# A change to a kernel

A Trainium2 kernel in raw Bass. Each change is traced through the code before it is run; then its result is given, and at the end why.

## The inputs

From the reference program:

~~~python
D_MODEL = 1024
BATCH = 1
SEQ = 256
DEPTH = 2
GRID_W = 64
N_Q_HEADS = 8
N_KV_HEADS = 2
HEAD_DIM = 64
Q_BLOCK = 128
ROPE_THETA = 10000.0
ATTN_WIDTH = N_Q_HEADS * HEAD_DIM
KV_WIDTH = N_KV_HEADS * HEAD_DIM
SGU_GROUPS = 8
SGU_WIDTH = 512
SGU_GROUP_DIM = SGU_WIDTH // SGU_GROUPS
SGU_CHUNK = 128
Q_END = ATTN_WIDTH
K_END = Q_END + KV_WIDTH
V_END = K_END + KV_WIDTH
Z_END = V_END + 2 * SGU_WIDTH
GA_END = Z_END + D_MODEL
IN_COLS = GA_END + D_MODEL
N_EXPERTS = 64
TOP_K = 8
N_GROUPS = 8
TOPK_GROUPS = 4
EXPERT_FF = 256
SHARED_FF = 256
ROUTED_SCALE = 2.5
MOE_BLOCK = 128
ALPHA = (2 * DEPTH) ** 0.25
BETA = (8 * DEPTH) ** -0.25
CTX_LEN = 256
N_MIXERS = 2
N_ATT = (DEPTH + 1) // 2
N_RWKV = DEPTH // 2
ATT_Q_HEADS = D_MODEL // HEAD_DIM
ATT_KV_HEADS = ATT_Q_HEADS // 4
ATT_GROUP = ATT_Q_HEADS // ATT_KV_HEADS
WINDOW = 128
BLOCK = 128
ROPE_BASE = 10000.0
RWKV_HEADS = D_MODEL // HEAD_DIM
DECAY_LORA = 64
ICLR_LORA = 64
GATE_LORA = 128
D_FF = 4 * D_MODEL
def setup_inputs(seed=0):
    out = dict(first_inputs(seed))
    for name, value in second_inputs(seed + 1).items():
        if name != "x":
            out[name + "_2"] = value
    return out
def setup_inputs(seed=0):
    import zlib
    import numpy as np
    out = dict(_drawn_inputs(seed))
    spreads = {}
    factors = {'q_scale': 8.0,
     'k_scale': 8.0,
     'sgu_ln_g': 8.0,
     'sgu_ln_b': 8.0,
     'b_spatial': 8.0,
     'w_branch_a': 2.785,
     'att_q_gain_2': 8.0,
     'att_k_gain_2': 8.0,
     'att_sink_2': 8.0,
     'rwkv_w1_2': 5.009,
     'rwkv_w2_2': 4.826,
     'rwkv_gn_g_2': 2.769,
     'rwkv_gn_b_2': 28.036}
    for name, (base, spread) in spreads.items():
        noise = np.random.default_rng([zlib.crc32(name.encode()), seed]).standard_normal(out[name].shape)
        drawn = base * np.exp(spread * noise) if base else spread * noise
        out[name] = jnp.asarray(drawn.astype(out[name].dtype))
    for name, factor in factors.items():
        out[name] = (out[name] * factor).astype(out[name].dtype)
    return out
~~~

## The kernel

This version passes the check below. Parts that the changes do not touch are left out, as marked.

~~~python
import math
from contextlib import ExitStack
import numpy as np
import concourse.bass as bass
from concourse import mybir
from concourse.alu_op_type import AluOpType as ALU
ACT = mybir.ActivationFunctionType
F32 = mybir.dt.float32
F32R = mybir.dt.float32r
AX = mybir.AxisListType.X
ALPHA = 4.0 ** 0.25
NRING = 5
# ... lines 13 to 18 left out
class Values:
# ... lines 20 to 23 left out
    def last(self, *keys):
# ... lines 25 to 27 left out
        self.sem, self.at, self.n = sem, at, 0
    def __call__(self, key=None, by=1):
# ... lines 30 to 37 left out
class Banks:
    def __init__(self, tiles):
        self.tiles, self.of = tiles, {}
        self.restart()
    def restart(self):
        self.freed, self.turn, self.among = [() for _ in self.tiles], 0, range(8)
    def take(self, key, *freed):
        i = self.among[self.turn % len(self.among)]
        self.turn += 1
        return self.hold(i, key, *freed)
    def hold(self, i, key, *freed):
        old, self.freed[i], self.of[key] = self.freed[i], freed, self.tiles[i]
        return self.tiles[i], old
class Slots:
    def __init__(self, tiles, places, landed):
        self.places, self.tiles, self.landed, self.of, self.at = places, tiles, landed, {}, {}
# ... lines 54 to 56 left out
    def take(self, key, used):
        i = self.turn % self.size
        self.turn = i + 1
        old, self.used[i], self.of[key], self.at[key] = self.used[i], used, self.tiles[i], self.places[i]
        return i, self.tiles[i], old
# ... lines 62 to 73 left out
    def act(self, out, in_, func, key=None, bias=0.0, scale=1.0, accum=None):
        more = {} if accum is None else {"accum_out": accum}
        self.e.wait_ge(*self.done.now())
        self.e.activation(out, in_, func, bias=bias, scale=scale, **more).then_inc(*self.done(key))
    def cp(self, out, in_, key=None):
        self.act(out, in_, ACT.Copy, key)
    def fma(self, out, in_, scale, bias, key=None):
        self.act(out, in_, ACT.Identity, key, bias=bias, scale=scale)
# ... lines 82 to 84 left out
    def tt(self, out, a, b, op, key=None):
        self.e.wait_ge(*self.done.now())
        self.e.tensor_tensor(out, a, b, op).then_inc(*self.done(key))
    def stt(self, out, a, s, b, op0, op1, key=None):
        self.e.wait_ge(*self.done.now())
        self.e.scalar_tensor_tensor(out, a, s, b, op0, op1).then_inc(*self.done(key))
    def ts(self, out, a, s1, s2, op0, op1, key=None):
        more = (s1, None, op0) if op1 is None else (s1, s2, op0, op1)
        self.e.wait_ge(*self.done.now())
        self.e.tensor_scalar(out, a, *more).then_inc(*self.done(key))
    def fma(self, out, in_, scale, bias, key=None):
        self.ts(out, in_, scale, bias, ALU.mult, ALU.add, key)
    def red(self, out, a, op, key=None):
        self.e.wait_ge(*self.done.now())
        self.e.tensor_reduce(out, a, AX, op).then_inc(*self.done(key))
    def rcp(self, out, a, key=None):
        self.e.wait_ge(*self.done.now())
        self.e.reciprocal(out, a).then_inc(*self.done(key))
    def cp(self, out, a, key=None):
        self.e.wait_ge(*self.done.now())
        self.e.tensor_copy(out, a).then_inc(*self.done(key))
    def ms(self, out, value, key=None):
        self.e.wait_ge(*self.done.now())
        self.e.memset(out, value).then_inc(*self.done(key))
    def top8(self, out, a, key=None):
        self.e.wait_ge(*self.done.now())
        self.e.max(out, a).then_inc(*self.done(key))
    def drop8(self, out, vals, a, imm, key=None):
        self.e.wait_ge(*self.done.now())
        self.e.match_replace(out, vals, a, imm).then_inc(*self.done(key))
    def bns(self, out, a, key=None):
        self.e.wait_ge(*self.done.now())
        self.e.bn_stats(out, a).then_inc(*self.done(key))
    def bna(self, out, a, key=None):
        self.e.wait_ge(*self.done.now())
        self.e.bn_aggr(out, a).then_inc(*self.done(key))
    def scan(self, out, a, b, key=None):
# ... lines 122 to 129 left out
def group(pe, out, pairs, start=True, stop=True):
    ins = None
    for i, (a, b) in enumerate(pairs):
        ins = pe.matmul(out, a, b, start=start and i == 0, stop=stop and i == len(pairs) - 1)
    return ins
def program(nc, D, out):
    ctx = ExitStack()
    with ctx:
        def sb(name, n):
            return ctx.enter_context(nc.sbuf_tensor(name, [128, n], F32))
        at = Values()
# ... lines 141 to 144 left out
        with nc.sbuf_tensor("rounded", [128, NROUND], F32R) as rounded:
            pass
        arena = sb("arena", ARENA + NRING * 2048)
        XS = sb("XS", 2048)
        ident = sb("ident", 128)
# ... lines 150 to 164 left out
        psum = Banks([ctx.enter_context(nc.psum_tensor(f"ps{i}", [128, 512], F32)) for i in range(8)])
# ... lines 166 to 168 left out
        made = signal("pe_made")
# ... lines 170 to 177 left out
        tiles = [arena[:, o:o + 2048] for o in place]
# ... lines 179 to 197 left out
        def load(sp, key, used, src, parts=None, also=()):
            i, tile, old = weights.take(key, [used, *also])
# ... lines 200 to 204 left out
            dst = tile[:, 0:src.shape[1]] if parts is None else tile.rearrange("p (a b) -> p a b", a=parts)
            sp.dma_start(dst, src).then_inc(*weights.landed[i](key, 16))
        def freed(pe, old):
            for key in old:
                pe.wait_ge(*at[key])
# ... lines 210 to 224 left out
        def mods(blk, l, *vs):
            return at.last(*[("mod", blk, l, v, 3) for v in vs])
# ... lines 227 to 230 left out
        def pe_pump(pe):
            def opens(n, blk, l, v, q):
                w = weights.of["ada", n].rearrange("p (k c) -> p k c", k=8)
                b, old = psum.take(("ada rows", n), ("ada stage", n))
# ... lines 235 to 241 left out
            def closes(n, blk, l, v, q):
                st = stage[:, n % 2 * 256:n % 2 * 256 + 256]
                b, old = psum.take(("ada turned", n), ("ada out", n))
# ... lines 245 to 248 left out
                else:
                    pe.wait_ge(*at["ident"])
                    for c in range(2):
                        ins = pe.transpose(b[:, c * 128:c * 128 + 128], st[:, c * 128:c * 128 + 128], ident[:, :])
                ins.then_inc(*made(("ada turned", n)))
            return Pump(opens, closes)
        def dve_pump(dve):
            do = VectorSteps(dve, formed)
            def opens(n, blk, l, v, q):
                if n > 1:
                    dve.wait_ge(*at["ada turned", n - 2])
                dve.wait_ge(*at["ada rows", n])
                do.cp(stage[:, n % 2 * 256:n % 2 * 256 + 256], psum.of["ada rows", n][:, 0:256], ("ada stage", n))
            def closes(n, blk, l, v, q):
                b = psum.of["ada turned", n]
                dve.wait_ge(*at["ada turned", n])
# ... lines 265 to 290 left out
        def turned_pe(pe, l, which):
            xk = XS[:, :].rearrange("p (t d k) -> p t k d", t=2, k=8)
            for k2 in range(4):
                b, old = psum.take(("turned", l, which, k2), ("turned out", l, which, 2 * k2 + 1))
                freed(pe, old)
                for kk in range(2):
                    for t in range(2):
                        c = kk * 256 + t * 128
                        ins = pe.transpose(b[:, c:c + 128], xk[:, t, 2 * k2 + kk, :], ident[:, :])
                ins.then_inc(*made(("turned", l, which, k2)))
        def turned_out(eng, do, mine, dst, l, which):
            o = l * 32 + which * 16
            for k in range(8):
                if k // 2 % 2 != mine:
                    continue
                if k % 2 == 0:
                    eng.wait_ge(*at["turned", l, which, k // 2])
                do.fma(dst[:, k * 256:k * 256 + 256], psum.of["turned", l, which, k // 2][:, k % 2 * 256:k % 2 * 256 + 256],
                       mod1[:, o + 8 + k:o + 9 + k], mod1[:, o + k:o + k + 1], ("turned out", l, which, k))
        def turned_done(eng, l, which):
            eng.wait_ge(*at["turned out", l, which, 5])
            eng.wait_ge(*at["turned out", l, which, 7])
# ... lines 313 to 332 left out
        def rope_dve(dve, do, key, src, tmp, nt, nh, gain, cs, sn, swap):
            ss = small[:, 64:64 + nt * nh].rearrange("p (t h) -> p t h", t=nt)
            do.tt(tmp, src, src, ALU.mult)
# ... lines 336 to 338 left out
            do.tt(src, src, bc(ss, 3, 64), ALU.mult)
            do.tt(src, src, bc(gain, 1, nt), ALU.mult)
            for t in range(2):
                s_, t_ = src[:, t], tmp[:, t]
# ... lines 343 to 397 left out
        def attend_pe(pe, pump, H):
            name = H.name
            psum.among = range(6)
            for what, h, g in H.order():
                if what == "scores":
                    nk = 256 * H.spans[h]
                    for t in range(2):
                        b, old = psum.take((name, "s", h, t), (name, "p", h, t))
# ... lines 406 to 408 left out
                        if masked:
                            o = 128 - 128 * t
                            ins = pe.matmul(b[:, o:o + 128], ident[:, :], H.mask[:, t, o:o + 128], start=False, stop=True)
# ... lines 412 to 415 left out
                elif what == "turn":
                    b, old = psum.take((name, "turned", h, g), (name, "turned out", h, g))
                    freed(pe, old)
                    pe.wait_ge(*at[name, "p", h, 1])
                    for c in range(2):
                        for t in range(2):
                            o, kc = c * 256 + t * 128, (2 * g + c) * 128
                            ins = pe.transpose(b[:, o:o + 128], H.weights_of(h, t)[:, kc:kc + 128], ident[:, :])
                    ins.then_inc(*made((name, "turned", h, g)))
                elif what == "values":
# ... lines 426 to 430 left out
                    pe.wait_ge(*at[name, "turned out", h, g])
# ... lines 432 to 438 left out
                elif what == "back":
                    for i in range(2):
                        b, old = psum.take((name, "back", h, i), (name, "back out", h, i))
# ... lines 442 to 444 left out
                        for a in range(2):
                            for t in range(2):
                                o = (2 * i + a) * 128
                                ins = pe.transpose(b[:, a * 256 + t * 128:a * 256 + t * 128 + 128],
                                                   H.O[:, h, t, o:o + 128], ident[:, :])
                        ins.then_inc(*made((name, "back", h, i)))
            psum.among = range(8)
        def attend_out(eng, do, mine, H, what, h, g):
            name = H.name
            if what == "turn":
                ti, before = H.buffer(h, g)
                if ti == mine:
                    if before:
                        eng.wait_ge(*at[name, "values", *before])
                    eng.wait_ge(*at[name, "turned", h, g])
                    do.cp(H.PT[:, ti * 512:ti * 512 + 512], psum.of[name, "turned", h, g][:, 0:512],
                          (name, "turned out", h, g))
# ... lines 462 to 465 left out
        def attend_dve(dve, pump, H):
            do, name = VectorSteps(dve, formed), H.name
            for what, h, g in H.order():
                two = slice(2 * h, 2 * h + 2)
                all_ = slice(16 * h, 16 * h + 16)
# ... lines 471 to 499 left out
        def attend_act(act, H):
            do, name = ScalarSteps(act, acted), H.name
            for what, h, g in H.order():
                if what == "scores":
                    act.wait_ge(*at[name, "max", h])
                    if h > 3:
                        act.wait_ge(*at[name, "turned", h - 4, H.spans[h - 4] - 1])
# ... lines 507 to 510 left out
                elif what == "sinks":
                    all_ = slice(16 * h, 16 * h + 16)
# ... lines 513 to 515 left out
        def ended(eng, name, *others):
            for other in others:
                eng.wait_ge(*at["end", name, other])
# ... lines 519 to 521 left out
        class MixerMemory:
            def __init__(self):
                (self.hT, self.PQ, self.PQt, self.Z, self.GS, self.qT, self.kT, self.oaT, self.obT, self.yT,
# ... lines 525 to 529 left out
                self.Zv = self.Z.rearrange("p (t n) -> p t n", t=2)
# ... lines 531 to 541 left out
        M = MixerMemory()
# ... lines 543 to 548 left out
        def mixer_pool(pool, l):
# ... lines 550 to 554 left out
            for dst, src in ((M.gain, D["qk_gain"][l].partition_broadcast(128)), (M.tabs, D["rope1"]),
# ... lines 556 to 559 left out
                pool.dma_start(dst, src).then_inc(*tables["mixer"](("mixer", l), 16) if dst is M.ws else tables["mixer"](None, 16))
# ... lines 561 to 579 left out
        def mixer_pe(pe, pump, l):
            pump.until(0, l, 0, 1)
            pe.wait_ge(*at["ident"])
# ... lines 583 to 585 left out
            for i in range(7):
                w = weights.of["w_in", l, i].rearrange("p (k c) -> p k c", k=8)
                pe.wait_ge(*at["w_in", l, i])
                for t in range(2):
                    b, old = psum.take(("pz", l, i, t), ("pz out", l, i, t))
# ... lines 591 to 593 left out
            for i in range(7, 15):
                w = weights.of["w_in", l, i].rearrange("p (k c) -> p k c", k=8)
                pe.wait_ge(*at["w_in", l, i])
                for c in range(2):
                    b, old = psum.take(("gates", l, i, c), ("gates out", l, i, c))
# ... lines 599 to 604 left out
            for a in range(3):
                b, old = psum.take(("qkT", l, a), ("qkT out", l, a))
                freed(pe, old)
                for s in range(2):
                    for t in range(2):
                        if a < 2:
                            src = M.q4[:, t, 4 * a + 2 * s:4 * a + 2 * s + 2, :].rearrange("p h d -> p (h d)")
                        else:
                            src = M.TM[:, t * 256 + s * 128:t * 256 + s * 128 + 128]
                        ins = pe.transpose(b[:, s * 256 + t * 128:s * 256 + t * 128 + 128], src, ident[:, :])
# ... lines 615 to 620 left out
            for gg in range(2):
                b, old = psum.take(("sgu", l, gg), ("sgu out", l, gg))
# ... lines 623 to 629 left out
            for a in range(2):
                b, old = psum.take(("obT", l, a), ("obT out", l, a))
                freed(pe, old)
                for s in range(2):
                    for t in range(2):
                        ins = pe.transpose(b[:, s * 256 + t * 128:s * 256 + t * 128 + 128],
                                           M.Zv[:, t, (2 * a + s) * 128:(2 * a + s) * 128 + 128], ident[:, :])
# ... lines 637 to 641 left out
            for hf in range(2):
# ... lines 643 to 646 left out
                for c in range(4):
                    mt = hf * 4 + c
                    b, old = psum.take(("y", l, mt), ("y out", l, mt))
# ... lines 650 to 655 left out
            for i in range(4):
                w = weights.of["w_out", l, i].rearrange("p (k c) -> p k c", k=8)
                pe.wait_ge(*at["w_out", l, i])
                for t in range(2):
                    b, old = psum.take(("mixed", l, i, t), ("mixed out", l, i, t))
# ... lines 661 to 691 left out
        def mixer_dve(dve, pump, l):
# ... lines 693 to 701 left out
            def pairs(v):
                if len(v.shape) == 3:
                    w_ = v.rearrange("p h (j e) -> p h j e", e=2)
                    return w_[:, :, :, 0], w_[:, :, :, 1]
                w_ = v.rearrange("p (j e) -> p j e", e=2)
                return w_[:, :, 0], w_[:, :, 1]
            dve.wait_ge(*at["mixer", l])
            rope_dve(dve, do, ("mixer", l), M.q4, M.t4, 2, 10, M.g3, M.tb[:, 0], M.tb[:, 1], pairs)
# ... lines 710 to 757 left out
            do.stt(M.Z, XS[:, :], ALPHA, M.Z, ALU.mult, ALU.add)
            ln_dve(dve, do, ("mixer", l), M.Z, M.lg, M.lb, XS[:, :])
# ... lines 760 to 829 left out
        def moe_pe(pe, pump, l):
# ... lines 831 to 863 left out
            def down(wd, first, last):
                wv = wd.rearrange("p (j d) -> p j d", j=2)
                for t in range(2):
                    for nh in range(2):
                        for j in range(2):
                            ins = pe.matmul(psum.tiles[ACC + t * 2 + nh][:, :],
                                            E.HX[:, 512 + j * 256 + t * 128:512 + j * 256 + t * 128 + 128],
                                            wv[:, j, nh * 512:nh * 512 + 512], start=first and j == 0, stop=last and j == 1)
# ... lines 872 to 885 left out
            for p, new, Q, ks, n in rounds(l):
# ... lines 887 to 892 left out
                if p >= 0:
                    pe.wait_ge(*at["hp", l, p])
                    for j in range(2):
                        ins = pe.transpose(b[:, j * 128:j * 128 + 128], E.HP[:, j * 128:j * 128 + 128], ident[:, :])
# ... lines 897 to 899 left out
                if new is not None:
                    pe.wait_ge(*at["chosen", l, new // 2])
                    for t in range(2):
                        c = t * 256 + new % 2 * 128
                        ins = pe.transpose(b[:, 256 + t * 128:384 + t * 128], E.SelW[new // 2 % 2][:, c:c + 128], ident[:, :])
                ins.then_inc(*made(("turned back", l, p)))
# ... lines 906 to 948 left out
                def block():
                    for e in (2 * new, 2 * new + 1):
# ... lines 951 to 954 left out
                        b, old = psum.hold(3, ("over turned", l, e), ("over hw", l, e))
# ... lines 956 to 959 left out
                        with pe.If(full):
# ... lines 961 to 964 left out
                            for t in range(2):
                                pe.wait_ge(*at["over h", l, e, t])
                                for j in range(2):
                                    ins = pe.transpose(b[:, j * 256 + t * 128:j * 256 + t * 128 + 128],
                                                       E.HA[:, 512 + t * 256 + j * 128:640 + t * 256 + j * 128], ident[:, :])
                            ins.then_inc(*over_pe(("over turned", l, e)))
# ... lines 971 to 1033 left out
        def moe_dve(dve, pump, l):
# ... lines 1035 to 1048 left out
            for t in range(2):
# ... lines 1050 to 1053 left out
                e64 = slice(t * 64, t * 64 + 64)
# ... lines 1055 to 1111 left out
            for p, new, Q, ks, n in rounds(l):
                if p >= 0:
                    dve.wait_ge(*at["turned back", l, p])
                    do.cp(E.HTT, psum.tiles[p % 2][:, 0:256], ("htt", l, p))
                if new is not None:
                    b1 = psum.tiles[p % 2]
                    dve.wait_ge(*at["turned back", l, p])
                    do.red(E.ws[new % 2], b1[:, 256:512], ALU.add)
                    do.ts(E.ST[new % 2], b1[:, 256:512], 0.0, None, ALU.not_equal, None, ("st out", l, new))
                if p >= 0:
                    for nh in range(2):
                        y = slice(nh * 512, nh * 512 + 512)
# ... lines 1124 to 1133 left out
                def block():
                    more = VectorSteps(dve, over_dve)
                    for e in (2 * new, 2 * new + 1):
# ... lines 1137 to 1140 left out
                        dve.wait_ge(*at["over turned", l, e])
                        more.cp(E.HX[:, 512:1024], psum.of["over turned", l, e][:, :], ("over hw", l, e))
# ... lines 1143 to 1157 left out
        def norm_pe(pe, key, s, sq, *waits):
            b, old = psum.take((key, "squares", s), (key, "root", s))
# ... lines 1160 to 1206 left out
        def mlp_pe(pe, pump, l, nseg):
# ... lines 1208 to 1213 left out
            for i in range(16):
                w = weights.of["mlp1", l, i].rearrange("p (k c) -> p k c", k=8)
                pe.wait_ge(*at["mlp1", l, i])
                for c in range(2):
                    b, old = psum.take(("h1", l, 2 * i + c), ("relu", l, 2 * i + c))
# ... lines 1219 to 1221 left out
            for mt in range(8):
                b, old = psum.take(("mlp", l, mt), ("mlp added", l, mt))
# ... lines 1224 to 1275 left out
        B = AttentionMemory()
# ... lines 1277 to 1301 left out
        def turning_pe(pe, s, src):
            sv = src.rearrange("p (t n) -> p t n", t=2)
            for k2 in range(4):
                b, old = psum.take(("columns", s, k2), ("columns out", s, k2))
                freed(pe, old)
                for kk in range(2):
                    for t in range(2):
                        k = 2 * k2 + kk
                        ins = pe.transpose(b[:, kk * 256 + t * 128:kk * 256 + t * 128 + 128], sv[:, t, k * 128:k * 128 + 128],
                                           ident[:, :])
                ins.then_inc(*made(("columns", s, k2)))
        def attention_pe(pe, pump):
# ... lines 1314 to 1323 left out
            for i in range(6):
                w = weights.of["wqkv", i].rearrange("p (k c) -> p k c", k=8)
                pe.wait_ge(*at["wqkv", i])
                for t in range(4):
                    b, old = psum.take(("qkv", i, t), ("qkv out", i, t))
# ... lines 1329 to 1332 left out
            for a in range(12):
                b, old = psum.take(("qkT 2", a), ("qkT 2 out", a))
                freed(pe, old)
                for t in range(4):
                    if a < 8:
                        src = B.q4[:, t, 2 * a:2 * a + 2, :].rearrange("p h d -> p (h d)")
                    else:
                        src = B.TM[:, t * 512 + (a - 8) * 128:t * 512 + (a - 8) * 128 + 128]
                    ins = pe.transpose(b[:, t * 128:t * 128 + 128], src, ident[:, :])
# ... lines 1342 to 1348 left out
            for i in range(4):
                w = weights.of["w_o", i].rearrange("p (k c) -> p k c", k=8)
                pe.wait_ge(*at["w_o", i])
                for c in range(2):
                    b, old = psum.take(("attended", 2 * i + c), ("attended out", 2 * i + c))
# ... lines 1354 to 1420 left out
        class ScanMemory:
            def __init__(self):
                r, k_, kk, b_, sg0, sg1, vT, z0, z1, self.cs, self.bo, self.kvec = carve(
                    0, *[2048] * 7, 512, 512, 1088, 128, 8)
                self.base = 7 * 2048 + 1024 + 1088 + 128 + 8
                self.r, self.k, self.kk, self.b, self.vT = (v8(a) for a in (r, k_, kk, b_, vT))
                self.sg = v8(sg0), v8(sg1)
                self.Z = [z.rearrange("p (a v) -> p a v", a=8) for z in (z0, z1)]
# ... lines 1429 to 1432 left out
                self.Y = self.sg
# ... lines 1434 to 1439 left out
        R = ScanMemory()
        class ScanBuffers:
            def __init__(self, d):
                (AR, BK, GB, GK, GL0, GL1, Xn, Xt, Y, BN, KN, VN, C, Ep, pc) = carve(
                    R.base + d * 9240, *[1024] * 4, *[512] * 9, 520, 16)
                self.AR, self.BK, self.GB, self.GK = (
                    a.rearrange("p (a e t) -> p a e t", a=8, e=2) for a in (AR, BK, GB, GK))
                self.GL = [v8(GL0), v8(GL1)]
                self.Xn, self.Xt, self.Y, self.BN, self.KN, self.VN, self.C = (v8(a) for a in (Xn, Xt, Y, BN, KN, VN, C))
                self.T, self.U = self.GL[0], self.Y
# ... lines 1450 to 1456 left out
        SB = [ScanBuffers(d) for d in range(2)]
# ... lines 1458 to 1477 left out
        def features_pe(pe, pump, s):
# ... lines 1479 to 1482 left out
            def wide(m, src, qs):
                for q in qs:
                    w = weights.of["w_rkv", s, m, q].rearrange("p (k c) -> p k c", k=8)
                    b, old = psum.take(("wide", s, m, q), ("wide out", s, m, q))
                    freed(pe, old)
                    pe.wait_ge(*at["w_rkv", s, m, q])
                    for c in range(2):
                        for k in range(8):
                            if c == 0 and q == 0:
                                pe.wait_ge(*at["mix", s, m, k])
                            ins = pe.matmul(b[:, c * 256:c * 256 + 256], w[:, k, c * 128:c * 128 + 128], src[:, k, :],
                                            start=k == 0, stop=k == 7)
                    ins.then_inc(*made(("wide", s, m, q)))
            def lora(name, src, m, n, low, nd):
                w = weights.of[name + "1", s][:, 0:8 * n].rearrange("p (k c) -> p k c", k=8)
                b, old = psum.take(("low " + name, s), ("low " + name + " out", s))
# ... lines 1499 to 1501 left out
                group(pe, b[0:n, 0:256], [(w[:, k, :], src[:, k, :]) for k in range(8)]).then_inc(*made(("low " + name, s)))
# ... lines 1503 to 1505 left out
                for d in range(nd):
                    for q in range(4):
                        b, old = psum.take(("up " + name, s, d, q), ("up " + name + " out", s, d, 2 * q + 1))
# ... lines 1509 to 1526 left out
        def sums_pe(pe, key, src, ready):
            pe.wait_ge(*at["scan"])
            pe.wait_ge(*at[ready])
            for q in range(4):
                b, old = psum.take((key, q), (key, "out", q))
                freed(pe, old)
                for c in range(2):
                    ins = pe.matmul(b[:, c * 256:c * 256 + 256], R.bo, src[:, 2 * q + c, :], start=True, stop=True)
                ins.then_inc(*made((key, q)))
        def features_act(act, s, before):
# ... lines 1537 to 1559 left out
            wide(2, R.vT, range(2))
            for q in range(4):
                act.wait_ge(*at[("kk", s), q])
                do.act(R.xx[:, 2 * q:2 * q + 2, :], halves_of((("kk", s), q)), ACT.Sqrt, (("kk", s), "out", q))
            wide(2, R.vT, range(2, 4))
            lora("a", 64, ACT.Copy, R.low[1], lambda d: vec("a0"), [R.aT])
            end(("features", s), "act", acted)
        def features_dve(dve, pump, s, before):
            do, key = VectorSteps(dve, formed), ("scan", s)
            ended(dve, before, "pe", "act")
            if s == 1:
                do.ts(R.kvec, vec("k_a"), -1.0, 1.0, ALU.mult, ALU.add)
                for d in range(2):
                    do.ms(R.Z[d], 0.0, ("z", "start", d))
                do.ms(scanm, 1.0)
                do.ms(scanm.rearrange("p (c t) -> p c t", t=64)[:, :, 0:1], 0.0)
                pump.until(1, 1, 0, 1, 2)
            hp, xx = R.hp, R.xx
            do.ms(hp[:, :, 0:1], 0.0)
            do.ms(hp[:, :, 257:258], 0.0)
            norm_dve(dve, do, key, 1, 0, s, R.mixa, R.R, R.AB, R.dst_of)
            dve.wait_ge(*at[key, "normed", s, 7])
            do.tt(xx, hp[:, :, 0:256], hp[:, :, 2:258], ALU.add)
            do.stt(xx, xx, 0.5, hp[:, :, 1:257], ALU.mult, ALU.subtract)
            bufs = [R.mixa, R.mixb]
            def mix(m, dst):
                mu = vec(f"mu{m}")
                m = {0: 0, 1: 3, 2: 1, 3: 2, 4: 4, 5: 5}[m]
                for k in range(8):
                    do.stt(dst[:, k, :], xx[:, k, :], mu[:, k:k + 1], hp[:, k, 1:257], ALU.mult, ALU.add, ("mix", s, m, k))
            n = 0
            if s == 0:
                mix(0, bufs[0])
                n = 1
            mix(1, bufs[n % 2])
            if s == 0:
                dve.wait_ge(*at["wide", s, 0, 3])
            mix(2, bufs[(n + 1) % 2])
            dve.wait_ge(*at["low w", s])
            mix(3, bufs[(n + 2) % 2])
            dve.wait_ge(*at["wide", s, 1, 3])
            mix(4, bufs[(n + 3) % 2])
            if s == 0:
                mix(5, R.xg)
            for d in range(2):
                dve.wait_ge(*at["up w out", s, d, 7])
                sg = R.sg[d].rearrange("p k t -> p (k t)")
                for q in range(4):
                    f = slice(q * 512, q * 512 + 512)
                    do.scan(sg[:, f], scanm, sg[:, f])
            dve.wait_ge(*at["wide out", s, 1, 3])
            for k in range(8):
                do.ts(R.kk[:, k, :], R.k[:, k, :], vec("k_k")[:, k:k + 1], None, ALU.mult, None)
            do.tt(xx, R.kk, R.kk, ALU.mult, ("kk squared", s))
            dve.wait_ge(*at[("kk", s), "out", 3])
            do.ts(xx, xx, 1e-12, None, ALU.max, None)
            do.rcp(xx, xx)
            do.tt(R.kk, R.kk, xx, ALU.mult)
            dve.wait_ge(*at["up a out", s, 0, 7])
            do.tt(R.b, R.kk, R.aT, ALU.mult)
            for k in range(8):
                do.ts(R.aT[:, k, :], R.aT[:, k, :], vec("k_a")[:, k:k + 1], R.kvec[:, k:k + 1], ALU.mult, ALU.add)
            do.tt(R.k, R.k, R.aT, ALU.mult)
            end(("features", s), "dve", formed)
        def chunks(d):
            return range(4) if d == 0 else range(3, -1, -1)
        def in_turn(*ways):
            ways = list(ways)
            while ways:
                for w in list(ways):
                    if next(w, "over") == "over":
                        ways.remove(w)
        def steps(s, d):
            order = list(chunks(d))
            for j, c in enumerate(order):
                if j:
                    z = "z", s, d, order[j - 1]
                else:
                    z = ("z", "start", d) if s == 1 else ("z", 1, d, order[-1])
                yield j, c, z, order[j + 1] if j < 3 else None
        def each_head():
# ... lines 1641 to 1646 stand in the diff
            def bank(key, *freed_by):
# ... lines 1648 to 1727 stand in the diff
            def bank(key):
                return v8(psum.of[key][:, :])
            def out(dst, key):
                act.wait_ge(*at[key])
                do.cp(dst, bank(key), (key[0] + " out", *key[1:]))
            def decays(j, c):
                sums = R.sg[d][:, :, c * 64:c * 64 + 64]
                if j:
                    act.wait_ge(*at["k", s, d, chunks(d)[j - 1]])
                do.act(m.pc[j % 2], sums[:, :, 63], ACT.Exp, ("pc", s, d, c), scale=-EXPM05)
                if d == 0:
                    if j:
                        act.wait_ge(*at["ar", s, d, chunks(d)[j - 1]])
                    do.act(m.C, sums, ACT.Exp, ("inverse", s, d, c), scale=EXPM05)
                    do.act(m.Ep[:, :, 1:65], sums, ACT.Exp, ("decays", s, d, c), scale=-EXPM05)
                else:
                    act.wait_ge(*at["from the end", s, d, c])
                    do.act(m.C, m.Ep[:, :, 0:64], ACT.Exp, ("inverse", s, d, c), scale=EXPM05)
                    do.act(m.Ep, m.Ep, ACT.Exp, ("decays", s, d, c), scale=-EXPM05)
            for j, c, _, after in steps(s, d):
                def key(*what):
                    return what[0], s, d, c, *what[1:]
                if j == 0:
                    decays(0, c)
# ... lines 1752 to 1760 stand in the diff
                    if lev == 2 and after is not None:
                        decays(j + 1, after)
                    yield
                    yield
                out(m.T, key("t"))
                yield
                out(m.U, key("u"))
                yield
                if s == 0:
                    out(R.Y[d][:, :, c * 64:c * 64 + 64], key("y"))
                yield
        def scan_dve(dve, s, d):
            do, m, ne = VectorSteps(dve, formed), SB[d], 2 if s == 0 else 1
            def bank(key):
                return v8(psum.of[key][:, :])
            def from_the_end(c):
                sums = R.sg[d][:, :, c * 64:c * 64 + 64]
                do.tt(m.Ep[:, :, 1:65], bc(sums[:, :, 63], 2, 64), sums, ALU.subtract)
                do.cp(m.Ep[:, :, 0], sums[:, :, 63], ("from the end", s, d, c))
            def scaled(j, c):
                t = slice(c * 64, c * 64 + 64)
                if j:
                    dve.wait_ge(*at["y" if s == 0 else "dz", s, d, chunks(d)[j - 1]])
                dve.wait_ge(*at["decays", s, d, c])
                do.stt(m.AR[:, :, 0, :], R.kk[:, :, t], -1.0, m.after, ALU.mult, ALU.mult, ("ar", s, d, c) if s else None)
                if s == 0:
                    do.tt(m.AR[:, :, 1, :], R.r[:, :, t], m.until, ALU.mult, ("ar", s, d, c))
            dve.wait_ge(*at["scan"])
            if d == 0:
                do.ms(m.Ep[:, :, 0:1], 1.0)
            for j, c, z, after in steps(s, d):
                def key(*what):
                    return what[0], s, d, c, *what[1:]
                if j == 0:
                    if d == 1:
                        from_the_end(c)
                    scaled(0, c)
                for name, dst in (("gb", m.GB), ("gk", m.GK)):
                    for q in range(ne):
                        dve.wait_ge(*at[key(name, q)])
                        n = 8 // ne
                        do.tt(dst[:, n * q:n * q + n, 0:ne, :],
                              psum.of[key(name, q)][:, :].rearrange("p (a e t) -> p a e t", a=n, e=ne),
                              bc(m.mG[:, 0:ne, :], 1, n), ALU.mult, key(name + " out", q))
                yield
                yield
                yield
                for lev in range(1, 6):
                    if lev == 1 and d == 1 and after is not None:
                        from_the_end(after)
                    yield
                    if lev < 5:
                        dve.wait_ge(*at[key("xn", lev)])
                        dve.wait_ge(*at[key("xn out", 0)])
                        do.tt(m.Xn, m.Xn, bank(key("xn", lev)), ALU.add, key("xn out", lev))
                    dve.wait_ge(*at[key("xt", lev)])
                    do.tt(m.Xt, m.Xt, bank(key("xt", lev)), ALU.add, key("xt out", lev))
                    yield
                yield
                yield
                dve.wait_ge(*at[key("dz")])
                do.tt(R.Z[d], R.Z[d], bank(key("dz")), ALU.add, key("dz out"))
                dve.wait_ge(*at[key("pc")])
                do.tt(R.Z[d], R.Z[d], bc(m.pc[j % 2], 2, 64), ALU.mult, key("z"))
                if after is not None:
                    scaled(j + 1, after)
                yield
        def scan_pool(pool, s, d):
            do, m = VectorSteps(pool, filled), SB[d]
            def grown(j, c):
                t = slice(c * 64, c * 64 + 64)
                if j:
                    pool.wait_ge(*at["kn", s, d, chunks(d)[j - 1]])
                pool.wait_ge(*at["inverse", s, d, c])
                do.tt(m.BK[:, :, 0, :], R.b[:, :, t], m.C, ALU.mult, ("b", s, d, c))
                do.tt(m.BK[:, :, 1, :], R.k[:, :, t], m.C, ALU.mult, ("k", s, d, c))
            for j, c, z, after in steps(s, d):
                def key(*what):
                    return what[0], s, d, c, *what[1:]
                if j == 0:
                    grown(0, c)
                pool.wait_ge(*at[key("gb out", 1 if s == 0 else 0)])
                do.tt(m.GL[0], m.GB[:, :, 0, :], bc(m.level[0], 1, 8), ALU.mult)
                do.tt(m.Xt, m.GL[0], bc(m.I, 1, 8), ALU.add, key("xt out", 0))
                do.tt(m.GL[1], m.GB[:, :, 0, :], bc(m.level[1], 1, 8), ALU.mult, key("level", 1))
# ... lines 1846 to 1848 left out
                for lev in range(1, 6):
                    if lev < 5:
                        if lev > 1:
                            pool.wait_ge(*at[key("ax", lev - 1)])
                        do.tt(m.GL[(lev + 1) % 2], m.GB[:, :, 0, :], bc(m.level[lev + 1], 1, 8), ALU.mult,
                              key("level", lev + 1))
                    if lev == 3 and after is not None:
# ... lines 1856 to 1870 left out
        def rwkv_pe(pe, pump):
# ... lines 1872 to 1876 left out
            for d in range(2):
                w = weights.of["g1", d][:, 0:1024].rearrange("p (k c) -> p k c", k=8)
                b, old = psum.take(("gate low", d), ("gate low out", d))
# ... lines 1880 to 1882 left out
                sums_pe(pe, ("mean", d), R.Y[d], ("end", ("scan", 0), "act"))
# ... lines 1884 to 1887 left out
                for q in range(4):
                    b, old = psum.take(("gate up", d, q), ("gate up out", d, q))
# ... lines 1890 to 1896 left out
            for i in range(4):
                w = weights.of["rw_o", i].rearrange("p (k c) -> p k c", k=8)
                pe.wait_ge(*at["rw_o", i])
                for c in range(2):
                    b, old = psum.take(("read out", 2 * i + c), ("read out added", 2 * i + c))
# ... lines 1902 to 1905 left out
        def rwkv_act(act):
# ... lines 1907 to 1913 left out
            for d in range(2):
# ... lines 1915 to 1919 left out
                do.act(R.tq, R.Y[d], ACT.Square, ("centred", d))
# ... lines 1921 to 1925 left out
        def rwkv_dve(dve, pump):
# ... lines 1927 to 1939 left out
            for q in range(4):
                dve.wait_ge(*at["bonus", q])
                do.tt(bonus[:, 2 * q:2 * q + 2, :], R.vT[:, 2 * q:2 * q + 2, :], halves_of(("bonus", q)), ALU.mult,
                      ("bonus", "out", q))
            for d in range(2):
                Yd = R.Y[d]
# ... lines 1946 to 1961 left out
            do.tt(R.Oh, R.Y[0], R.Y[1], ALU.add, "both")
# ... lines 1963 to 1967 left out
        def last_pe(pe):
            pe.wait_ge(*at["end", ("mlp", 1), "dve"])
            for k2 in range(4):
                b, old = psum.take(("rows", k2), ("rows out", k2))
                freed(pe, old)
                for t in range(2):
                    for kk in range(2):
                        k = 2 * k2 + kk
                        ins = pe.transpose(b[:, t * 256 + kk * 128:t * 256 + kk * 128 + 128], X[0][:, k, t * 128:t * 128 + 128],
                                           ident[:, :])
# ... lines 1978 to 2050 left out
        def pool(gp):
            gp.memset(ident[:, :], 0.0).then_inc(*filled("zeros"))
            gp.wait_ge(*at["zeros"])
            gp.affine_select(out=ident[:, :], in_=ident[:, :], compare_op=ALU.not_equal, fill=1.0, base=0,
                             pattern=[[-1, 128]], channel_multiplier=1).then_inc(*filled("ident"))
# ... lines 2056 to 2071 left out
        for engine in (sync, tensor, scalar, vector, pool):
            engine(rehearsal)
        at.counting = False
# ... lines 2075 to 2092 left out
def vs(v):
    return np.ascontiguousarray(np.asarray(v).reshape(-1, 128).T)
def both(a, f):
    return np.stack([f(a[l]) for l in range(a.shape[0])])
def layout(I):
    I = {k: np.asarray(v) for k, v in I.items()}
# ... lines 2099 to 2108 left out
    for l in range(2):
        b = I["b_ada"][l].reshape(6, 1024)
        put(f"b_ada{l}", np.concatenate([vi(b[i]) for i in (0, 1, 3, 4)], 1))
        put(f"b_sp{l}", np.ascontiguousarray(I["b_spatial"][l].T))
# ... lines 2113 to 2157 left out
    row, col = (t // 64 - 2).astype(np.float32), (t % 64 - 32).astype(np.float32)
# ... lines 2159 to 2166 left out
def layout2(I):
# ... lines 2168 to 2199 left out
        same = i[:, None] // (2 * m_) == i[None, :] // (2 * m_)
        return (same & (i[:, None] % (2 * m_) < m_) & (i[None, :] % (2 * m_) >= m_)).astype(np.float32)
    parts = []
    for d in range(2):
        f = (lambda x: x) if d == 0 else (lambda x: x.T)
        parts += [np.tile(f(x), (2, 1)) for x in [up, inc] + [half(2 ** lev) for lev in range(6)]]
# ... lines 2206 to 2226 left out
~~~

## The check

Each version is built for the chip and then run in the instruction-level simulator with its race detector on. The run must end, and the outputs must be finite and agree with the reference within bounds. A version can fail by a data race, a semaphore race, a deadlock, NaN or inf, wrong values, a read of memory that it has not written, or a refusal by the build. The simulator fills memory that was never written with NaN and refuses most reads of bytes that still belong to an earlier tile.

## Change 1, to the kernel above

~~~diff
--- before.py
+++ after.py
@@ -1641,6 +1641,8 @@
             for a in range(8):
                 for o in (0, 64):
                     yield a, slice(o, o + 64)
+        def other(o):
+            return slice(64, 128) if o.start == 0 else slice(0, 64)
         def scan_pe(pe, s, d):
             m, ne = SB[d], 2 if s == 0 else 1
             Z = R.Z[d]
@@ -1648,80 +1650,111 @@
                 b, old = psum.take(key, *freed_by)
                 freed(pe, old)
                 return v8(b[:, :])
-            def heads(b, lhs, rhs, start=True, stop=True):
+            def heads(b, lhs, rhs, start=True, stop=True, cross=False):
                 for a, o in each_head():
-                    ins = pe.matmul(b[o, a, :], lhs[o, a, :], rhs[o, a, :], start=start and a == 0, stop=stop and a == 7)
-                return ins
-            def turned(b, src):
+                    yield pe.matmul(b[other(o) if cross else o, a, :], lhs[o, a, :], rhs[o, a, :], start=start and a == 0,
+                                    stop=stop and a == 7)
+            def turned(b, src, cross=False):
                 for a, o in each_head():
-                    ins = pe.matmul(b[o, a, :], src[o, a, :], ident[o, o], start=True, stop=True)
-                return ins
+                    yield pe.matmul(b[other(o) if cross else o, a, :], src[o, a, :], ident[o, o], start=True, stop=True)
+            def pairs(b, q, e, cross):
+                for a in range(8 // ne * q, 8 // ne * (q + 1)):
+                    for o in (slice(0, 64), slice(64, 128)):
+                        f = (a - 8 // ne * q) * 64 * ne
+                        yield pe.matmul(b[other(o) if cross else o, f:f + 64 * ne], m.BK[o, a, e, :],
+                                        m.AR[o, a, 0:ne, :].rearrange("p e t -> p (e t)"), start=True, stop=True)
+            def alternate(*ways):
+                for ends in zip(*ways):
+                    pass
+                return ends
             for j, c, z, _ in steps(s, d):
                 def key(*what):
                     return what[0], s, d, c, *what[1:]
                 pe.wait_ge(*at[key("ar")])
-                for e, name in ((0, "gb"), (1, "gk")):
-                    pe.wait_ge(*at[key("b" if e == 0 else "k")])
-                    for q in range(ne):
-                        b, old = psum.take(key(name, q), key(name + " out", q))
-                        freed(pe, old)
-                        for a in range(8 // ne * q, 8 // ne * (q + 1)):
-                            for o in (slice(0, 64), slice(64, 128)):
-                                f = (a - 8 // ne * q) * 64 * ne
-                                ins = pe.matmul(b[o, f:f + 64 * ne], m.BK[o, a, e, :],
-                                                m.AR[o, a, 0:ne, :].rearrange("p e t -> p (e t)"), start=True, stop=True)
-                        ins.then_inc(*made(key(name, q)))
-                yield
-                b = bank(key("bn"), key("bn out"))
-                turned(b, m.BK[:, :, 0, :]).then_inc(*made(key("bn")))
-                b = bank(key("kn"), key("kn out"))
-                turned(b, m.BK[:, :, 1, :]).then_inc(*made(key("kn")))
-                b = bank(key("vn"), key("vn out"))
-                turned(b, R.vT[:, :, c * 64:c * 64 + 64]).then_inc(*made(key("vn")))
-                yield
-                b = bank(key("xn", 0), key("xn out", 0))
+                pe.wait_ge(*at[key("b")])
+                pe.wait_ge(*at[key("k")])
+                for q in range(ne):
+                    gb, old = psum.take(key("gb", q), key("gb out", q))
+                    freed(pe, old)
+                    gk, old = psum.take(key("gk", q), key("gk out", q))
+                    freed(pe, old)
+                    gb, gk = alternate(pairs(gb, q, 0, False), pairs(gk, q, 1, True))
+                    gb.then_inc(*made(key("gb", q)))
+                    gk.then_inc(*made(key("gk", q)))
+                yield
+                bn = bank(key("bn"), key("bn out"))
+                kn = bank(key("kn"), key("kn out"))
+                bn, kn = alternate(turned(bn, m.BK[:, :, 0, :]), turned(kn, m.BK[:, :, 1, :], True))
+                bn.then_inc(*made(key("bn")))
+                kn.then_inc(*made(key("kn")))
+                yield
+                xn = bank(key("xn", 0), key("xn out", 0))
+                vn = bank(key("vn"), key("vn out"))
                 pe.wait_ge(*at[key("xt out", 0)])
-                turned(b, m.Xt).then_inc(*made(key("xn", 0)))
+                xn, vn = alternate(turned(xn, m.Xt), turned(vn, R.vT[:, :, c * 64:c * 64 + 64], True))
+                xn.then_inc(*made(key("xn", 0)))
+                vn.then_inc(*made(key("vn")))
                 yield
                 for lev in range(1, 6):
                     b = bank(key("ax", lev), key("ax out", lev))
                     pe.wait_ge(*at[key("level", lev)])
                     pe.wait_ge(*at[key("xn out", lev - 1)])
-                    heads(b, m.GL[lev % 2], m.Xn).then_inc(*made(key("ax", lev)))
+                    ax, = alternate(heads(b, m.GL[lev % 2], m.Xn))
+                    ax.then_inc(*made(key("ax", lev)))
                     yield
+                    pe.wait_ge(*at[key("ax out", lev)])
+                    pe.wait_ge(*at[key("xt out", lev - 1)])
                     if lev < 5:
                         b = bank(key("xn", lev), key("xn out", lev))
-                        pe.wait_ge(*at[key("ax out", lev)])
-                        pe.wait_ge(*at[key("xt out", lev - 1)])
-                        heads(b, m.Xt, m.Y).then_inc(*made(key("xn", lev)))
+                        xn, = alternate(heads(b, m.Xt, m.Y))
+                        xn.then_inc(*made(key("xn", lev)))
                     b = bank(key("xt", lev), key("xt out", lev))
+                    if lev < 5:
+                        xt, = alternate(heads(b, m.Y, m.Xt))
+                    else:
+                        t = bank(key("t"), key("t out"))
+                        pe.wait_ge(*at[key("vn out")])
+                        pe.wait_ge(*at[key("gk out", ne - 1)])
+                        xt, crossed = alternate(heads(b, m.Y, m.Xt),
+                                                heads(t, m.GK[:, :, 0, :], m.VN, stop=False, cross=True))
+                    xt.then_inc(*made(key("xt", lev)))
                     if lev == 5:
-                        pe.wait_ge(*at[key("ax out", lev)])
-                        pe.wait_ge(*at[key("xt out", lev - 1)])
-                    heads(b, m.Y, m.Xt).then_inc(*made(key("xt", lev)))
+                        crossed.then_inc(*made(key("t crossed")))
                     yield
-                b = bank(key("t"), key("t out"))
-                pe.wait_ge(*at[key("vn out")])
-                pe.wait_ge(*at[key("gk out", ne - 1)])
-                heads(b, m.GK[:, :, 0, :], m.VN, stop=False)
                 pe.wait_ge(*at[z])
-                heads(b, m.AR[:, :, 0, :], Z, start=False).then_inc(*made(key("t")))
+                pe.wait_ge(*at[key("t crossed")])
+                if s == 0:
+                    y = bank(key("y"), key("y out"))
+                    t, crossed = alternate(heads(t, m.AR[:, :, 0, :], Z, start=False),
+                                           heads(y, m.VN, m.GK[:, :, 1, :], stop=False, cross=True))
+                else:
+                    dz = bank(key("dz"), key("dz out"))
+                    t, crossed = alternate(heads(t, m.AR[:, :, 0, :], Z, start=False),
+                                           heads(dz, m.KN, m.VN, stop=False, cross=True))
+                t.then_inc(*made(key("t")))
+                crossed.then_inc(*made(key("y crossed" if s == 0 else "dz crossed")))
                 yield
                 b = bank(key("u"), key("u out"))
                 pe.wait_ge(*at[key("t out")])
                 pe.wait_ge(*at[key("xt out", 5)])
-                heads(b, m.Xt, m.T).then_inc(*made(key("u")))
-                dz = bank(key("dz"), key("dz out"))
-                heads(dz, m.KN, m.VN, stop=False)
                 if s == 0:
-                    y = bank(key("y"), key("y out"))
-                    heads(y, Z, m.AR[:, :, 1, :], stop=False)
-                    heads(y, m.VN, m.GK[:, :, 1, :], start=False, stop=False)
+                    dz = bank(key("dz"), key("dz out"))
+                    u, crossed = alternate(heads(b, m.Xt, m.T), heads(dz, m.KN, m.VN, stop=False, cross=True))
+                else:
+                    u, = alternate(heads(b, m.Xt, m.T))
+                u.then_inc(*made(key("u")))
+                if s == 0:
+                    crossed.then_inc(*made(key("dz crossed")))
+                    pe.wait_ge(*at[key("y crossed")])
+                    alternate(heads(y, Z, m.AR[:, :, 1, :], start=False, stop=False))
                 yield
                 pe.wait_ge(*at[key("u out")])
-                heads(dz, m.BN, m.U, start=False).then_inc(*made(key("dz")))
+                pe.wait_ge(*at[key("dz crossed")])
+                last, = alternate(heads(dz, m.BN, m.U, start=False))
+                last.then_inc(*made(key("dz")))
                 if s == 0:
-                    heads(y, m.U, m.GB[:, :, 1, :], start=False).then_inc(*made(key("y")))
+                    last, = alternate(heads(y, m.U, m.GB[:, :, 1, :], start=False))
+                    last.then_inc(*made(key("y")))
                 yield
         def scan_act(act, s, d):
             do, m = ScalarSteps(act, acted), SB[d]
@@ -1752,9 +1785,9 @@
                 yield
                 out(m.BN, key("bn"))
                 out(m.KN, key("kn"))
+                yield
+                out(m.Xn, key("xn", 0))
                 out(m.VN, key("vn"))
-                yield
-                out(m.Xn, key("xn", 0))
                 yield
                 for lev in range(1, 6):
                     out(m.Y, key("ax", lev))
~~~

### Trace

**Step 1. Inventory, in diff order.**
- `other(o)`: returns the opposite 64-partition half.
- `heads`, `turned`: become generators, with `cross` sending the output to `other(o)`.
- `pairs`, `alternate`: new; they interleave two matmul streams.
- gb/gk: taken in the order gb0, gk0, gb1, gk1; gk is crossed; both `b` and `k` are waited for first.
- bn/kn: interleaved, kn crossed. vn moves beside xn 0, crossed.
- Levels: `ax out` and `xt out` waits are hoisted. At level 5, bank t is taken and GK·VN is crossed into it, with new signal `t crossed`.
- t stage: y (s=0) or dz (s=1) is taken and its VN term crossed; new signals `y crossed`, `dz crossed`.
- u stage: for s=0 dz is crossed, then Z·AR is added into y. Last stage adds BN·U and U·GB.
- `scan_act`: copy order becomes bn, kn | xn 0, vn.

**Step 2. Python mechanics.** Does a generator lose a matmul or return the wrong end? `heads` and `turned` yield 16 times. `pairs` for ne=2, q=0 covers a=0..3 over two halves, 8 times; for ne=1 it yields 16. Both members of every `alternate` have equal length, and zip stops on the first generator, so none is issued alone. `xn, vn = alternate(turned(xn, ...), ...)` binds the tile as argument `b` before the name is reassigned. The tile `t` is last used as the argument of its own reassignment; `y` and `dz` stay tiles until the final stage, since results go to `last`. The unassigned-result call `alternate(heads(y, Z, ...))` runs its loop fully. No lost issue.

**Step 3. Do the halves come back right?** Head at half o: gk writes `b[other(o), f...]`, and DVE copies GK without moving partitions, so GK holds the head at other(o). The mask `m.mG` comes from `np.tile(f(x), (2, 1))`, equal in both halves. kn and vn are crossed likewise. Then `heads(t, m.GK[...], m.VN, cross=True)` reads both at other(o) and writes to o. KN·VN into dz and VN·GK into y are both crossed with both operands swapped. BN, Xn, Xt, GB, AR, Z, T, U are all straight. Every product pairs operands in the same half. No printed consumer of GK, KN or VN exists outside `scan_pe`.

**Step 4. Accumulation bits.** In t, the crossed a=0 matmuls carry start: o=0 clears the upper two quadrants, o=64 the lower two. For a=1..7 the bits of their columns are clear, so they overwrite and set. The later AR·Z pass has `start=False` and adds everywhere. For y the starter is now VN·GK, and `heads(y, Z, ..., start=False, stop=False)` adds; U·GB adds and stops. For dz, KN·VN starts and BN·U adds. The interleaved partner always sits in another bank, and a clear reaches only its own bank. Sums are unchanged apart from order.

**Step 5. Row tiles colliding in PSUM.** The Trainium skill's PSUM page says two TensorE writes from different row tiles of one tiling mode into one bank × quadrant, with no synchronization between them, raise a collision. Inside gb: row 0 writes the lower half, row 64 the upper. Inside gk: row 0 upper, row 64 lower. Each bank half sees one row tile. The exposed places are where crossed and straight passes share a bank: t, y and dz. For t, `pe.wait_ge(*at[key("t crossed")])` stands before AR·Z. For y, `pe.wait_ge(*at[key("y crossed")])` stands before Z·AR. For dz, `pe.wait_ge(*at[key("dz crossed")])` stands before BN·U in both s. The increment rides on the last crossed matmul, and the skill's TensorE page says matmuls complete in program order, so it covers all 16. U·GB after Z·AR in y uses the same row tile per half. Reused banks pass through `freed`, which waits for the reader's copy.

**Step 6. Signal order.** `gb.then_inc` precedes `gk.then_inc`, and gb's last matmul is issued just before gk's. The same holds for bn/kn, xn/vn, xt/`t crossed`, t/crossed and u/crossed. The counted values match issue order; one engine raises them in order.

**Step 7. Can the bank rotation deadlock?** The eight-bank turn is global; the driver lines are left out, but `in_turn` suggests d=0 and d=1 alternate at yields. Taking s=0 and numbering from level 5: xt5_0=0, t_0=1, xt5_1=2, t_1=3, y_0=4, y_1=5, u_0=6, dz_0=7, u_1=8, dz_1=9. u_1 needs `xt out 5` of d=0, already produced; dz_1 needs `t out` of d=0, whose matmuls came one stage before. Next chunk: gb0=10 and gk0=11 need xt5_1 and t_1; gb1=12 and gk1=13 need y_0 and y_1 out, whose final matmuls precede in the last stage. d=1's four takes, 14..17, need u_0, dz_0, u_1, dz_1, likewise issued. bn_0=18 needs gb0 out; xn0_0=22, vn_0=23 need d=1's gb0 and gk0 outs; ax1 at 26, 27 need bn_0, kn_0; xn1 and xt1 of d=0 need bn_1 and kn_1. Backwards, t_0 needs index −7, level 4's ax of d=1, and y_0 needs −4, level 4's xn of d=1; both copies are available.

For s=1: dz_0=4, dz_1=5, u_0=6, u_1=7; gb/gk take 8..11 and bn_0=12 waits for `dz out`, already enabled. No cycle.

**Step 8. Copy order on ScalarE.** Stage two copies bn and kn; stage three xn 0 then vn, which PE signals in that order. xn 0 depends on the pool's `xt out 0`, which needs only gb out, so vn waiting behind it closes no loop. DVE walks gb0, gb1, gk0, gk1, all of which PE issues without needing this chunk's DVE copies.

**Step 9. Reads before writes.** GK·VN waits for `vn out` and `gk out` of ne−1. KN is read in KN·VN without its own wait, but kn's copy precedes vn's on the same ScalarE counter, and each `act` waits for the previous one, so `vn out` covers it. BN·U waits for `u out`, later on that counter. The first crossed y pass reads GK[:, :, 1], covered by `gk out, 1`.

**Step 10. Overwrites.** VN is overwritten next chunk after the wait on vn, a PE value later than every VN read. BK is regrown after `kn`; bn and kn reads both precede that mark. AR is rewritten after y (s=0) or dz (s=1), both later in PE order than AR's last read. Z is updated after dz; Z·AR into y is issued before dz's final increment. T sits on GL[0], last read by ax 4, before t. U sits on Y, whose xt 5 read precedes u. The crossed streams read none of these aliases late.

**Step 11. Legality.** K=64, M=64 with rows from 0 or 64 and output at 64 or 0: the skill says row comes from operand start and column from output start, each at 0/32/64/96. Outputs stay within one bank: 128 columns for ne=2, ending at 512 for a=3; for ne=1, 64·8=512.

**Step 12. Weighing.** No fault emerged. The riskiest access is the straight AR·Z accumulation into bank t after crossed writes from the other row tile, closed by the wait on `t crossed`. Residual doubt lies in the left-out driver order and pool lines. The forecast is that the version will pass.

Verdict before the run: it passes the check (chance of passing: 88 in 100).

### Result

The version passed the check. It also gave the right result on a Trainium2 chip.

## Why change 1 passed

A near version failed with a data race:

~~~text
PsumBankConflict: PSUM bank conflict (core 0): PE WRITE(ps1) and the earlier PE WRITE(ps1) both use PSUM bank 1, partitions 0-31, and nothing orders them: the earlier instruction is PE instruction #8830 and engine PE is only synchronized with PE instructions through #8829. PSUM collision: two Tensor Engine matmuls from different row tiles (stationary operands at SBUF partitions 64 and 0, tiling mode 64x64) write the same PSUM bank quadrant (partitions 0-63 and 0-63) without ordering. The PE array runs different row tiles of one tiling mode concurrently; on trn2 this is NRT error 1004 (PSUM_COLLISION) at 4 or more fp32 columns per matmul and silently wrong sums at 1-2 columns.
[cut]
~~~

From that version to this one:

~~~diff
--- before.py
+++ after.py
@@ -1718,6 +1718,7 @@
                         xt, crossed = alternate(heads(b, m.Y, m.Xt),
                                                 heads(t, m.GK[:, :, 0, :], m.VN, stop=False, cross=True))
+                    xt.then_inc(*made(key("xt", lev)))
+                    if lev == 5:
                         crossed.then_inc(*made(key("t crossed")))
-                    xt.then_inc(*made(key("xt", lev)))
                     yield
                 pe.wait_ge(*at[z])
@@ -1727,11 +1728,10 @@
                     t, crossed = alternate(heads(t, m.AR[:, :, 0, :], Z, start=False),
                                            heads(y, m.VN, m.GK[:, :, 1, :], stop=False, cross=True))
-                    crossed.then_inc(*made(key("y crossed")))
                 else:
                     dz = bank(key("dz"), key("dz out"))
                     t, crossed = alternate(heads(t, m.AR[:, :, 0, :], Z, start=False),
                                            heads(dz, m.KN, m.VN, stop=False, cross=True))
-                    crossed.then_inc(*made(key("dz crossed")))
                 t.then_inc(*made(key("t")))
+                crossed.then_inc(*made(key("y crossed" if s == 0 else "dz crossed")))
                 yield
                 b = bank(key("u"), key("u out"))
@@ -1741,9 +1741,9 @@
                     dz = bank(key("dz"), key("dz out"))
                     u, crossed = alternate(heads(b, m.Xt, m.T), heads(dz, m.KN, m.VN, stop=False, cross=True))
-                    crossed.then_inc(*made(key("dz crossed")))
                 else:
                     u, = alternate(heads(b, m.Xt, m.T))
                 u.then_inc(*made(key("u")))
                 if s == 0:
+                    crossed.then_inc(*made(key("dz crossed")))
                     pe.wait_ge(*at[key("y crossed")])
                     alternate(heads(y, Z, m.AR[:, :, 1, :], start=False, stop=False))
~~~

The place where it could most easily break is bank t at level 5. The crossed GK·VN matmuls and the later straight AR·Z matmuls write the same quadrants from different row tiles. The PSUM and TensorE tiling rule, from the skill page and restated by the message, demands an order there. `pe.wait_ge(*at[key("t crossed")])` supplies it only if its value can be reached by nothing earlier.

`alternate` issues the last `xt` matmul just before the last crossed one. Here `xt.then_inc(...)` draws its value first, so "t crossed" has the later value.

The near version called `crossed.then_inc(*made(key("t crossed")))` first. The crossed key then had the lower value, which the earlier `xt` increment already met. That fits the message: PE is synchronized through #8829 and the unordered write is #8830. It also fits the row tiles, 64 and 0, both writing partitions 0-63: the last crossed matmul reads half 64 and writes half 0, then AR·Z starts from half 0.

The message does not name the pair, but of the three swapped pairs only t is left uncovered. For y and dz the near version swapped values too, but the waits on `t out` and `u out` follow ScalarE waits on the higher value, which also covers the crossed matmul.

The trace in hindsight. The forecast was right. Steps 5 and 6 decided it: step 5 names t, y and dz as the exposed banks, and step 6 checks that "The counted values match issue order", exactly what the near version broke. The bank numbers of step 7 recount correctly, for example t_0=1 reusing index −7, level 4's ax of d=1. The printed `in_turn` does alternate its generators at each yield; step 7's guess was that the left-out driver lines hand it both directions, and the pass shows that no deadlock arises. Step 12's doubt about the pool lines is settled likewise for the run made.

To carry over. When two matmul streams are interleaved and each end signals one counted semaphore, check that the values are drawn in the order in which the two last matmuls are issued, above all where the wait guards a bank written from another row tile.
